# A change to a kernel

A Trainium2 kernel in raw Bass. Each change is traced through the code before it is run; then its result is given, and at the end why.

## The inputs

From the reference program:

~~~python
D_MODEL = 1024
BATCH = 1
SEQ = 512
DEPTH = 2
DEC_BATCH = 8
DEC_SEQ = 1
PAST_LEN = 4096
PAGE_SIZE = 128
MLA_HEADS = 8
Q_RANK = 384
KV_RANK = 256
NOPE_DIM = 64
ROPE_DIM = 32
V_DIM = 64
MLA_WIDTH = MLA_HEADS * V_DIM
ROPE_THETA = 10000.0
Q_BLOCK = 128
GMLP_GROUPS = 8
GMLP_CHUNK = 128
GMLP_WIDTH = 512
GMLP_GDIM = GMLP_WIDTH // GMLP_GROUPS
GLA_HEADS = 4
GLA_DK = 64
GLA_DV = 128
GLA_KW = GLA_HEADS * GLA_DK
GLA_VW = GLA_HEADS * GLA_DV
GLA_GATE_RANK = 16
GLA_TAU = 16.0
GLA_CHUNK = 64
N_BRANCH = 3
D_FF = ((8 * D_MODEL // 3 + 255) // 256) * 256
IN_SPLITS = (Q_RANK, KV_RANK, ROPE_DIM, GMLP_WIDTH, GMLP_WIDTH, GLA_KW, GLA_KW, GLA_VW,
             GLA_GATE_RANK, GLA_VW, N_BRANCH * D_MODEL)
D_IN = sum(IN_SPLITS)
kernel_name = 'hybrid_mla_gmlp_gla_decoder_step'
~~~

The reference program's inputs, by name, type and shape:

~~~text
x_prompt: float32 [1, 512, 1024]
x_sample: float32 [8, 1, 1024]
cache_ckv: float32 [2, 320, 128, 256]
cache_krope: float32 [2, 320, 128, 32]
state_gla: float32 [2, 8, 4, 64, 128]
page_table: int32 [8, 32]
g_mix: float32 [2, 1024]
w_in: float32 [2, 1024, 6320]
g_q: float32 [2, 384]
w_uq: float32 [2, 384, 8, 96]
g_kv: float32 [2, 256]
w_uk: float32 [2, 256, 8, 64]
w_uv: float32 [2, 256, 8, 64]
g_v: float32 [2, 512]
b_v: float32 [2, 512]
w_s: float32 [2, 8, 128, 128]
b_s: float32 [2, 8, 128]
w_a2: float32 [2, 16, 256]
b_a: float32 [2, 256]
g_gla: float32 [2, 128]
w_pa: float32 [2, 512, 1024]
w_pb: float32 [2, 512, 1024]
w_pc: float32 [2, 512, 1024]
w_o: float32 [2, 1024, 1024]
g_ffn: float32 [2, 1024]
w_gu: float32 [2, 1024, 5632]
w_down: float32 [2, 2816, 1024]
g_final: float32 [1024]
~~~

## The kernel

This version passes the check below. Parts that the changes do not touch are left out, as marked.

~~~python
import numpy as np
from contextlib import ExitStack
import concourse.bass as bass
from concourse import mybir
F32, F32R, BF16, I32 = mybir.dt.float32, mybir.dt.float32r, mybir.dt.bfloat16, mybir.dt.int32
ALU, ACT, AX = mybir.AluOpType, mybir.ActivationFunctionType, mybir.AxisListType
D, TP, TS, DEPTH, DEC = 1024, 512, 8, 2, 8
T, HT = TP + TS, (TP + TS) // 2
KD = D // 128
PAGE, NPG = 128, 32
H, QR, KVR, NOPE, ROPE = 8, 384, 256, 64, 32
GW, GH, GV = 512, 4, 128
DFF = 2816
KF = DFF // 128
C_Q, C_KV, C_KR, C_U, C_V = 0, 384, 640, 672, 1184
C_GQ, C_GK, C_GV, C_GA, C_GG, C_GATE = 1696, 1952, 2208, 2720, 2736, 3248
SC = float((NOPE + ROPE) ** -0.5)
NEG = -1e30
LEVELS = [16, 8, 4, 2, 1, 32, 64]
POFF = {3: 0, 0: 512, 2: 640, 1: 1024}
TOFF = {0: 0, 1: 512, 3: 896, 2: 1024}
G_MIX, G_Q, G_KV, G_V, B_V, B_A, G_GLA, G_FFN, G_FIN = 0, 8, 11, 13, 17, 21, 23, 24, 32
RAW_RING, W_RING, AHEAD = 5, 3, 2
K_SLOTS, V_SLOTS = 3, 6
KCOL = 2 * PAGE + PAGE * ROPE // 128
KEY_FILLERS = ("gg00", "gg01", "gq0", "gk0", "gv00", "gv01", "gq1", "gk1", "gv10", "gv11", "gg10", "gg11")
KEYS_FIRST = 2
# ... lines 28 to 39 stand in the diff
    inv = np.power(np.float32(10000.0), -np.arange(16, dtype=np.float32) * np.float32(2.0) / np.float32(32.0)).astype(np.float32)
    ang = (pos[None, :] * inv[:, None]).astype(np.float32)
    cos, sin = np.cos(ang), np.sin(ang)
    cos2, sin2 = np.concatenate([cos, cos]), np.concatenate([-sin, sin])
    one = np.ones((64, T), np.float32)
    rot = np.concatenate([one, cos2, sin2, cos2, sin2, one, one[:32], cos2, sin2, one[:32]])
    rot = rot.reshape(3, 128, T).transpose(1, 0, 2).reshape(128, 3 * T)
    i = np.arange(128)
    ident = np.eye(128)
    neg = np.where(i[None, :] <= i[:, None], 0.0, NEG)
    tri = (i[:, None] <= i[None, :]).astype(np.float32)
    row, col = i[:, None] % 32, np.arange(32)[None, :]
    lev = [(row // L + 1 == col // L) & (col // L % 2 == 1) for L in LEVELS[:5]] + [row == col]
    lev = np.stack(lev, 1).reshape(128, -1)
    fold = np.zeros((128, 2, 4, ROPE))
    for d in range(32):
        for half in (0, 32):
            fold[64 + half + d, 0, :, d] = 1.0
            fold[half + d, 1, :, d] = 1.0
    row, col = i[:, None], i[None, :] % 32
    foldk = ((row == 32 + col) | (row == 64 + col)).astype(np.float32)
    new = np.full((128, 8), NEG)
    pick = np.zeros((128, 2))
    for p in range(128):
        g = p % 32 // 8
        if g < 2:
            new[p, 4 * g + p // 32] = 0.0
            pick[p, g] = 1.0
    parts = {"rot": rot, "ident": ident, "neg": neg, "tri": tri, "lev": lev,
             "fold": fold.reshape(128, 256), "foldk": foldk, "new": np.concatenate([new, pick], 1)}
    return {"c_" + k: np.ascontiguousarray(v, np.float32) for k, v in parts.items()}
def gain_columns(v):
    names = ("g_mix", "g_q", "g_kv", "g_v", "b_v", "b_a", "g_gla", "g_ffn")
    per_layer = [v[n].reshape(DEPTH, -1, 128) for n in names]
    last = np.stack([v["g_final"].reshape(-1, 128)] * DEPTH)
    return np.ascontiguousarray(np.concatenate(per_layer + [last], axis=1).transpose(0, 2, 1))
def spatial_rows(v):
    bias = v["b_s"].reshape(DEPTH, 4, 2, 128).transpose(0, 2, 1, 3).reshape(DEPTH, 2, 512)
    first = v["w_s"][:, :, 0, 0].reshape(DEPTH, 4, 2).transpose(0, 2, 1)
    return np.ascontiguousarray(np.repeat(np.concatenate([bias, first], axis=2), 64, axis=1))
def host_slab(name, v, l):
    def rows(w, k0, nk, cols):
        return w[l][128 * k0:128 * (k0 + nk), cols].reshape(nk, 128, -1).transpose(1, 0, 2).reshape(128, -1)
    def block(c, m=128):
        return np.arange(c, c + m)
    if name == "kg":
        d, low_rank = np.arange(32), C_GA + np.arange(32) % 16
        return rows(v["w_in"], 0, 8, np.concatenate([low_rank, C_KR + d, C_KR + (d + 16) % 32, low_rank]))
    if name == "uv":
        return rows(v["w_uv"], 0, 2, block(0, 512))
    if name[:2] == "uk":
        return rows(v["w_uk"], 0, 2, block(128 * int(name[2])))
    if name[0] == "q":
        d, swapped = np.arange(32), (np.arange(32) + 16) % 32
        h = int(name[1])
        parts = [np.arange(64), 64 + d, 64 + swapped] if h % 2 == 0 else [64 + d, 64 + swapped, np.arange(64)]
        return rows(v["w_uq"], 0, 3, 96 * h + np.concatenate(parts))
    if name[0] == "P":
        return rows(v[("w_pa", "w_pb", "w_pc")[int(name[1])]], 0, 4, block(128 * int(name[2])))
    if name[:2] == "wo":
        return rows(v["w_o"], 0, 8, block(128 * int(name[2])))
    if name[:2] in ("gt", "up"):
        return rows(v["w_gu"], 0, 8, block((DFF if name[:2] == "up" else 0) + 128 * int(name[2:])))
    if name[:2] == "dn":
        i = int(name[3])
        return rows(v["w_down"], 8 * i, min(8, KF - 8 * i), block(128 * int(name[2])))
    if name[:2] == "gv":
        c = C_GV + (2 * int(name[2]) + int(name[3])) * 128
    elif name[:2] == "gg":
        c = C_GG + (2 * int(name[2]) + int(name[3])) * 128
    elif name[:3] == "ckv":
        c = C_KV + int(name[3]) * 128
    elif name[:2] in ("cq", "gq", "gk"):
        c = {"cq": C_Q, "gq": C_GQ, "gk": C_GK}[name[:2]] + int(name[2]) * 128
    elif name[0] == "g":
        c = C_GATE + int(name[1]) * D + int(name[2]) * 128
    else:
# ... lines 117 to 126 left out
def laid_out(v):
# ... lines 128 to 138 left out
    out["cache_keys"] = np.ascontiguousarray(np.concatenate([latent, roped], axis=-1))
    out["cache_vals"] = v["cache_ckv"]
    uk = v["w_uk"].reshape(DEPTH, KVR, 4, 128).transpose(0, 2, 3, 1)
# ... lines 142 to 149 left out
class Signals:
# ... lines 151 to 161 left out
    def mark(self, key, event=None, by=1):
        sem = self.sem(key)
        self.count[key] += by
        self.last = (key, self.count[key])
        if event is not None:
            layer = -1 if event.split()[0] in ("raw", "whi", "wlo") else self.layer
            assert (layer, event) not in self.at, event
            self.at[layer, event] = self.last
        return sem, by
    def same(self, event, other):
        self.at[self.layer, event] = self.at[self.layer, other]
    def upto(self, event, layer=None):
        if not self.known:
            return self.sem("pages_loaded"), 16
        layer = self.layer if layer is None else layer
        key, value = self.known[layer, event] if (layer, event) in self.known else self.known[-1, event]
        return self.sem(key), value
# ... lines 179 to 181 left out
def plan():
    groups, slabs, narrow = [], [], set()
    def lin(*names):
        for n in names:
            groups.append(n)
            slabs.append((n, n))
    lin("ckv0")
    groups.append("n1")
    lin("ckv1", "kg")
    groups.append("nkv")
    lin("cq0")
    groups.append("kf")
    lin("cq1", "cq2")
    groups.extend(["nq", "v01", "v23", "smpT"])
    slabs.append(("uv", "v23"))
    def key(j):
        groups.append(f"k{j}")
        slabs.append((f"uk{j}", f"k{j}"))
    def scores(h):
        groups.extend([f"s{h}a", f"s{h}b"])
# ... lines 202 to 206 left out
    for h in range(8):
        if h < 7:
            scores(h + 1)
        if h:
            groups.append(f"o{h - 1}")
        groups.append(f"pt{h}a")
        if h in PROMPT_FILLERS:
            lin(PROMPT_FILLERS[h])
        else:
            groups.extend({4: ["bm"], 5: ["ql"], 7: ["bv", "Sn"]}[h])
        if h % 2 == 0 and h < 6:
            key((h + 2) // 2)
        groups.append(f"pt{h}b")
        if h + 3 < 8:
            lin(f"q{h + 3}")
    groups.extend(["K0", "o7"])
    wide = len(groups)
    for n, name in enumerate(KEY_FILLERS):
        lin(name)
        groups.extend(f"K{w // 4}" for w in range(KEY_START[n], KEY_START[n + 1]) if w % 4 == 0)
        if n == 1:
            groups.extend(["vt01", "vt23"])
        if n == 3:
            groups.extend([f"mx{i}" for i in range(4)])
    groups.extend(["at", "as"])
    lin("g10")
    groups.extend(["pn", "pt0n", "O"])
    for c in range(8):
        if c < 7:
            groups.append(f"pt{c + 1}n")
        if c == 2:
            groups.append("bb")
# ... lines 239 to 241 left out
    groups.extend(["Vt0", "Vt1", "D0", "D1", "Ot"])
    lin("g01")
    between = (["oh", "Ks0"], ["P00", "Us0"], ["Ks1", "g02", "os0"], ["P01", "Us1"], ["g03", "os1"], ["P02"], ["g04"])
    for n, names in enumerate(between):
        groups.extend([f"L{2 * n}", f"L{2 * n + 1}"])
        for name in names:
            (lin if name[0] in "gP" else groups.append)(name)
    groups.extend(["Kt0", "Kt1"])
    lin("P03")
    groups.extend(["U0", "U1"])
    lin("g05")
    groups.append("oc0")
    lin("P04")
    groups.extend(["no00", "no01", "oc1"])
    lin("g06")
    groups.extend(["no10", "no11"])
# ... lines 258 to 263 left out
    for f in range(KF):
        lin(f"gt{f}")
        if f == 0:
            groups.append("n2")
        lin(f"up{f}")
    for m in range(8):
        groups.append(f"dn{m}")
        slabs.extend((f"dn{m}{i}", f"dn{m}") for i in range(3))
# ... lines 272 to 283 left out
def places(groups, narrow):
    at, before, held, turn = {}, {}, {}, 0
    first, used = {}, [-3, -3, -2, -2, -4, -4, -1, -1]
    for n, g in enumerate(groups):
# ... lines 288 to 297 left out
        elif g in ("mx1", "mx3"):
# ... lines 299 to 312 left out
        before[g] = sorted({held[b] for b in banks if b in held}, key=groups.index)
# ... lines 314 to 330 left out
def trunk(nc, a, known):
    groups, slabs, narrow = plan()
    first_bank, before, ahead = places(groups, narrow)
# ... lines 334 to 336 left out
    with stack:
        S = Signals(nc, stack, known)
        mark, upto, own = S.mark, S.upto, S.own
        cursor = [(nc.sbuf_base + 31) // 32 * 32]
        top = [0]
        def sb(name, shape, dt=F32):
            size = int(np.prod(shape[1:])) * mybir.dt.size(dt)
            t = nc.alloc_sbuf_tensor_at(name, shape, dt, offset=cursor[0])
            cursor[0] += (size + 31) // 32 * 32
            top[0] = max(top[0], cursor[0])
            return t
# ... lines 348 to 352 left out
        cursor[0] = raw_at
        wl = [sb(f"wl{i}", [128, 1024], F32R) for i in range(RAW_RING)]
        wh = [sb(f"wh{i}", [128, 1024], F32R) for i in range(W_RING)]
        sq_at = cursor[0]
        sq = [sb(f"sq{i}", [128, T]) for i in range(2)]
        yr = [sb(f"yr{i}", [128, T]) for i in range(2)]
        var_at = cursor[0]
# ... lines 360 to 372 left out
        cursor[0] = x_at
        brh[1], brl[1] = sb("hbh", [128, 4, T], F32R), sb("hbl", [128, 4, T], F32R)
        cursor[0] = x_at
        brh[0], brl[0] = sb("hah", [128, 4, T], F32R), sb("hal", [128, 4, T], F32R)
        cursor[0] = fixed
        oa = sb("oa", [128, 4, TP])
        kx_most = sb("kx_most", [128, 7, KCOL])
        mix_at = fixed + 16640
        cursor[0] = mix_at
        macc = sb("macc", [128, KD, T])
        after_acc = cursor[0]
        cursor[0] = mix_at
# ... lines 385 to 390 left out
        assert cursor[0] <= after_acc
        cursor[0] = after_acc
# ... lines 393 to 396 left out
        cursor[0] = sample_at
# ... lines 398 to 418 left out
        cursor[0] = mix_at
        wukT = sb("wukT", [128, 4, 2, 128])
        cursor[0] = mix_at + 4160
        kx_last = sb("kx_last", [128, 1, KCOL])
        cursor[0] = mix_at + 6240
        vtok = sb("vtok", [128, 4, 512])
        assert cursor[0] <= after_acc
        cursor[0] = tail_at
        wsT = sb("wsT", [128, 8, 128])
        bsb, w00 = sb("bsb", [128, 4, 128]), sb("w00", [128, 4])
        cursor[0] = tail_at
# ... lines 430 to 432 left out
        cursor[0] = sample_at
        wuvf = sb("wuvf", [128, 2, 512])
        Oacc, OT = sb("Oacc", [128, KVR]), sb("OT", [128, 2, 128])
        assert cursor[0] <= queries_at
        cursor[0] = queries_at
        qlz = sb("qlz", [128, 6, DEC, 32])
        ring_at = cursor[0]
        kpg = [sb(f"kpg{i}", [128, 4, 2, KCOL]) for i in range(K_SLOTS)]
        after_ring = cursor[0]
        assert ring_at + 4 * 8 * KCOL <= after_queries and cursor[0] <= after_heads
        cursor[0] = ring_at
        vpg = [sb(f"vpg{i}", [128, 4, KVR]) for i in range(V_SLOTS)]
        pT = [sb("pT0", [128, 4, 128])]
        pTn = sb("pTn", [8, 128])
        assert cursor[0] <= after_ring
        cursor[0] = queries_at
        vpg.append(sb("vpg6", [128, 4, KVR]))
        cursor[0] = mix_at + 4 * 2080
        vpg.extend(sb(f"vpg{i}", [128, 4, KVR]) for i in (7, 8))
        assert cursor[0] <= after_acc
        cursor[0] = after_ring
        scs = sb("scs", [128, NPG * PAGE])
        gqb_at = cursor[0]
        pT.append(sb("pT1", [128, 4, 128]))
        ysm = sb("ysm", [128, 4, TS])
        sgs = [sb(f"sg{i}", [128, 2, T]) for i in range(2)]
        efs, ebl = sb("efs", [128, 2, TS]), sb("ebl", [128, 2, 4])
        mxs, lc = sb("mxs", [128, 9]), sb("lc", [128, 9])
        nms, rec = sb("nms", [128, 2]), sb("rec", [128, 4])
        wa2 = sb("wa2", [17, 256])
        zsm = sb("zsm", [128, 2, 2 * TS])
        assert cursor[0] <= tail_at, (cursor[0], tail_at)
        cursor[0] = fixed
        gqs = [sb(f"gq{i}", [128, T]) for i in range(2)]
        gks = [sb(f"gk{i}", [128, T]) for i in range(2)]
        gvs = [sb(f"gv{i}", [128, 2, T]) for i in range(2)]
        assert cursor[0] <= mix_at
        cursor[0] = after_acc
        brh[2], brl[2] = sb("hch", [128, 4, T], F32R), sb("hcl", [128, 4, T], F32R)
        after_c = cursor[0]
        cursor[0] = sq_at
        ztok, stok = sb("ztok", [128, 4, 256]), sb("stok", [128, 4, 256])
        assert cursor[0] <= var_at
        cursor[0] = sq_at
        kvs = sb("kvs", [8, 3, 128])
        cursor[0] = var_at
        bts = [sb(f"bt{p}", [128, TP]) for p in range(2)]
        assert cursor[0] <= var_at + 4160
        cursor[0] = queries_at
        S0, S1 = sb("S0", [128, DEC, 128]), sb("S1", [128, DEC, 128])
        assert cursor[0] <= after_c
        cursor[0] = after_c
        Vts = [sb(f"Vt{p}", [128, 4, 2, 128]) for p in range(2)]
        cursor[0] += 2 * 4096
        kbts = [sb(f"kbt{p}", [128, 4, 128]) for p in range(2)]
        assert cursor[0] <= after_ring
        cursor[0] -= 2 * 4096 + 2 * 2048
        Ksel = sb("Ksel", [8, DEC, 128])
        cursor[0] -= 4096
        ATs = [sb(f"AT{p}", [128, 2, 4, 128]) for p in range(2)]
        cursor[0] = after_ring
        dds = [sb(f"dd{i}", [128, TP]) for i in range(3)]
        zzs = [sb(f"zz{i}", [128, TP]) for i in range(4)]
        ATd = [sb(f"ATd{p}", [128, 2, 4, 32]) for p in range(2)]
        assert cursor[0] <= after_ring + 16384
        cursor[0] -= 4096 + 2048
        hv, hr = [var, sb("hv1", [128, T])], [rs0, sb("hr1", [128, T])]
        cursor[0] = ring_at + 4 * 1024 * V_SLOTS
        assert after_c + 5 * 4096 <= cursor[0]
        Salls = [sb("Sall0", [128, 5, 128])]
        cursor[0] = after_ring
        Salls.append(sb("Sall1", [128, 5, 128]))
        cursor[0] = gqb_at
        gqb = sb("gqb", [128, 2, DEC, 2])
        cursor[0] = mix_at
        mh = sb("mh", [128, KD, T], F32R)
        cursor[0] = after_c
        ml = sb("ml", [128, KD, T], F32R)
# ... lines 511 to 516 stand in the diff
            return PS[:, first_bank[g] + b, :]
        def pair(g, n=HT):
            s = first_bank[g]
            return PS[:, s:s + 2, 0:n]
        def halves(ap):
            return ap.rearrange("p (a b) -> p a b", a=2)
        def rows(w, l, k0, nk, c0, m):
            return w[bass.ds(l, 1), k0 * 128:(k0 + nk) * 128, c0:c0 + m].rearrange("a (k p) m -> p (a k) m", p=128)
        slab_at = np.concatenate([[0], np.cumsum([slab_columns(n) for n, _ in slabs])]).tolist()
        def slab(name, hi):
            nk = nk_of(name)
            i, n = S.layer * NS + si[name], slab_columns(name)
            return (wh[i % W_RING][:, 0:n] if hi else wl[i % RAW_RING][:, 0:n]).rearrange("p (k m) -> p k m", k=nk)
        def wait_slab_used(eng, who, i):
            l, i = i // NS, i % NS
            name, last = slabs[i]
            is_last = i + 1 >= NS or slabs[i + 1][1] != last
# ... lines 534 to 545 stand in the diff
            return [(slice(0, 1), kx_most[:, 6:7, :]), (slice(1, 2), kx_last[:, :, :])]
        def load_slab(act, g):
            last = S.last
            l, i = g // NS, g % NS
            n = slab_columns(slabs[i][0])
            act.dma_start(raw[g % RAW_RING][:, 0:n], a["wpack"][bass.ds(l, 1), :, slab_at[i]:slab_at[i] + n].rearrange("a p m -> p (a m)")).then_inc(*mark(f"raw_loaded{g % RAW_RING}", f"raw {g}", 16))
            S.last = last
        pool_pages = a["cache_keys"].shape[1]
        def page_numbers(engine, u):
            return nc.values_load_multi_w_load_instructions(
                ptab[0:1, 8 * u:8 * u + 8], engines=[engine], min_val=0, max_val=pool_pages - 1,
                skip_runtime_bounds_check_because="the table was clamped to the pool on the chip")[1]
        block = stack.enter_context(nc.Block())
        @block.vector
        def _(dve):
            S.last = None
            S.enter(-1)
            split = [0]
            def weights(i):
                while split[0] <= min(max(S.layer, 0) * NS + i + AHEAD, DEPTH * NS - 1):
                    k = split[0]
                    n = slab_columns(slabs[k % NS][0])
                    s = k % RAW_RING
                    dve.wait_ge(*upto(f"whi {k}"))
                    dve.tensor_tensor(wl[s][:, 0:n], raw[s][:, 0:n], wh[k % W_RING][:, 0:n].bitcast(F32), ALU.subtract).then_inc(*mark("w_low_ready", f"wlo {k}"))
                    split[0] += 1
            def lo(name, pieces):
                dve.wait_ge(*upto(f"hi {name}"))
                for n, (dst, src, high) in enumerate(pieces):
                    ins = dve.tensor_tensor(dst, src, high.bitcast(F32), ALU.subtract)
                    if n == len(pieces) - 1:
                        ins.then_inc(*mark("low_ready", f"lo {name}"))
            def rsqrt(c, width, eps, out):
                dve.wait_ge(*upto(f"pe {c}"))
                dve.wait_ge(*own())
                dve.tensor_scalar(halves(var[:, :]), pair(c), 1.0 / width, eps, ALU.mult, ALU.add).then_inc(*mark("var_ready", f"free {c}"))
                dve.wait_ge(*upto(f"rs0 {c}"))
                dve.wait_ge(*own())
                dve.scalar_tensor_tensor(var[:, :], var[:, :], -0.5, rs0[:, :], ALU.mult, ALU.mult).then_inc(*mark("dve_step"))
                dve.wait_ge(*own())
                dve.tensor_tensor(var[:, :], var[:, :], rs0[:, :], ALU.mult).then_inc(*mark("dve_step"))
                dve.wait_ge(*own())
                dve.scalar_tensor_tensor(out[:, :], var[:, :], 1.5, rs0[:, :], ALU.add, ALU.mult).then_inc(*mark("dve_step", f"root {c}"))
                dve.wait_ge(*own())
            ycount = [0]
            def ynext():
                ycount[0] += 1
                return yr[(ycount[0] - 1) % 2]
            def normed(n, src, gain, dh, dl, prefix, place=None):
                pend = []
                for k in range(n):
                    y = place(k) if place else ynext()[:, :]
                    if k < 2:
                        dve.wait_ge(*own())
                    else:
                        dve.wait_ge(*upto(f"lo {prefix}{k - 2}"))
                    dve.scalar_tensor_tensor(y, src(k), gn[:, gain + k:gain + k + 1], var[:, :], ALU.mult, ALU.mult).then_inc(*mark("value_ready", f"y {prefix}{k}"))
                    pend.append((k, y))
                    if len(pend) == 2:
                        kk, yy = pend.pop(0)
                        lo(f"{prefix}{kk}", [(dl[:, kk, :], yy, dh[:, kk, :])])
                for kk, yy in pend:
                    lo(f"{prefix}{kk}", [(dl[:, kk, :], yy, dh[:, kk, :])])
            def evac(g, dst, src, e=None):
                dve.wait_ge(*upto(f"pe {g}"))
                dve.tensor_copy(dst, src).then_inc(*mark("dve_evac", e or f"free {g}"))
            def scaled_row(x, k, gain, prefix, layer):
                y = ynext()
                dve.wait_ge(*own())
                dve.tensor_scalar(y[:, :], x[:, k, :], gn[:, gain + k:gain + k + 1], None, ALU.mult).then_inc(*mark("value_ready", f"y {prefix}{k}"))
                return y
            dve.memset(ones[:, :], 1.0).then_inc(*mark("setup_step"))
            dve.wait_ge(*own())
            dve.memset(ga[:, :], 1.0)
            dve.memset(one1[:, :], 1.0).then_inc(*mark("setup_step", "ones"))
            for k in range(8):
                dve.wait_ge(*upto(f"hi h{k}"))
# ... lines 623 to 640 left out
            for l in range(DEPTH):
# ... lines 642 to 655 left out
                rsqrt("nkv", KVR, 1e-6, var)
# ... lines 657 to 682 left out
                    dve.tensor_tensor(halves(y[:, :]), pair(f"q{h}"), halves(rot[:, e, :]), ALU.mult).then_inc(*mark("value_ready", f"y q{h}"))
# ... lines 684 to 687 left out
                def keys(j):
# ... lines 689 to 702 left out
                    dve.tensor_scalar(nmx[e][:, :], mx[e][:, :], -SC, None, ALU.mult).then_inc(*mark("value_ready", f"nmx {h}"))
# ... lines 704 to 728 left out
                def latent_queries():
                    dve.wait_ge(*upto("pe q7"))
                    dve.wait_ge(*upto("pe k3"))
# ... lines 732 to 744 left out
                keys(0)
# ... lines 746 to 750 left out
                for h in range(8):
# ... lines 752 to 758 left out
                    if h % 2 == 0 and h < 6:
                        keys((h + 2) // 2)
# ... lines 761 to 772 left out
                dve.tensor_tensor(wsT[:, :, :], wsT[:, :, :], tri[:, :].unsqueeze(1).broadcast_to([128, 8, 128]), ALU.mult).then_inc(*mark("value_ready", "wsT"))
# ... lines 774 to 784 left out
                def spatial():
                    dve.wait_ge(*upto("u scaled"))
                    pend = []
                    for i in range(4):
# ... lines 789 to 797 left out
                        dve.tensor_tensor(y[:, :], y[:, :], uf[:, i, :], ALU.mult).then_inc(*mark("value_ready", f"y hb{i}"))
                        pend.append((i, y))
# ... lines 800 to 803 left out
                for n, name in enumerate(KEY_FILLERS):
# ... lines 805 to 813 left out
                    else:
                        p, e = int(name[2]), int(name[-1])
                        if name == "gv00":
                            dve.wait_ge(*upto("read K11"))
# ... lines 818 to 835 left out
                dve.tensor_scalar(nms[:, 1:2], nms[:, 0:1], -SC, None, ALU.mult).then_inc(*mark("value_ready", "nms"))
                def gate(j, m):
                    dve.wait_ge(*upto(f"pe g{j}{m}"))
                    dve.wait_ge(*own())
                    if (j, m) == (1, 0):
                        dve.wait_ge(*upto("lo hb3"))
# ... lines 842 to 867 left out
                        dve.tensor_tensor(dv[:, :, 1, :], bv[:, :, 1, :], ref, ALU.subtract).then_inc(*mark("value_ready", f"D {i}"))
# ... lines 869 to 889 left out
                for c in range(8):
                    if c:
                        gate(1, c)
                    if c < 7:
                        if c:
                            dve.wait_ge(*upto(f"read V{8 * c - 1}"))
# ... lines 896 to 899 left out
                        dve.tensor_tensor(zsm[:, 0, :], zsm[:, 0, :], zsm[:, 1, :], ALU.subtract).then_inc(*mark("value_ready", "lf"))
# ... lines 901 to 1042 left out
                    dve.tensor_tensor(y[:, :], y[:, :], sgs[p][:, e, :], ALU.mult).then_inc(*mark("value_ready", f"y hc{p}{e}"))
# ... lines 1044 to 1076 left out
                    dve.tensor_tensor(y[:, :], macc[:, m, :], gtmp[:, :], ALU.add).then_inc(*mark("value_ready", f"y mix{m}"))
# ... lines 1078 to 1119 left out
                    dve.tensor_tensor(halves(y[:, :]), pair(f"up{f}"), halves(fsig[f % 2][:, :]), ALU.mult).then_inc(*mark("value_ready", f"y ff{f}"))
# ... lines 1121 to 1140 left out
            for b in range(2):
                c = slice(HT * b, HT * b + HT)
                dve.wait_ge(*upto(f"pe dn7 half {b}"))
                dve.tensor_tensor(xT[:, 7, c], bank("dn7", b)[:, 0:HT], xT[:, 7, c], ALU.add).then_inc(*mark("last_row", f"last row {b}"))
# ... lines 1145 to 1544 left out
        def _(pe):
# ... lines 1546 to 1548 left out
            def begin(g):
                assert groups[done_groups[0]] == g, (g, groups[done_groups[0]])
# ... lines 1551 to 1560 left out
            def linear(g, parts, xh, xl, c0=0, full=T, ready=None, within={}):
# ... lines 1562 to 1564 left out
                for n in parts:
# ... lines 1566 to 1579 left out
                    if n != parts[-1]:
                        ins.then_inc(*mark("slab_read", f"read {n}"))
# ... lines 1582 to 1610 left out
            for l in range(DEPTH):
# ... lines 1612 to 1768 left out
                def keys(w):
# ... lines 1770 to 1774 left out
                    pe.wait_ge(*upto(f"keys {w}"))
# ... lines 1776 to 1780 left out
                    for t in range(4):
                        for bj in range(4):
                            for q, pages in key_pages(w, bj):
                                ins = pe.matmul(out[32 * bj:32 * bj + 32, q, 32 * t:32 * t + 32], qlz[:, 2 + t, 4 * g + bj, :],
                                                pages[:, :, 2 * PAGE:KCOL], start=False, stop=(g, t) == (1, 3) and q.stop == 2)
                    if w % 4 < 3:
                        ins.then_inc(*mark("keys_read", f"read K{w}"))
                    else:
                        ins.then_inc(*mark("group_ready", f"pe K{n}"))
                        S.same(f"read K{w}", f"pe K{n}")
# ... lines 1791 to 1796 left out
                def values(col):
                    c = col // 4
                    pe.wait_ge(*upto(f"free pt{c}n"))
                    for g in range(2):
                        u = 2 * col + g
                        pe.wait_ge(*upto(f"values {u}"))
                        for bj in range(4):
                            r = slice(32 * bj, 32 * bj + 32)
                            ins = pe.matmul(bank("O")[r, 256 * g:256 * g + 256], pT[c % 2][:, col % 4, r],
                                            vpg[VALUE_SLOT[u]][:, bj, :], start=False, stop=u == 63)
                        if u < 63:
                            ins.then_inc(*mark("values_read", f"read V{u}"))
# ... lines 1809 to 1832 left out
                for unit in range(KEYS_FIRST):
                    keys(unit)
                pv(7)
                for n, name in enumerate(KEY_FILLERS):
                    begin(name)
                    pe.wait_ge(*upto(f"wlo {l * NS + si[name]}"))
                    for k in range(8):
# ... lines 1840 to 1845 left out
                        if k in KEY_STEPS[n]:
                            keys(KEY_START[n] + KEY_STEPS[n].index(k))
# ... lines 1848 to 1880 left out
                for c in range(8):
# ... lines 1882 to 1892 left out
                    pe.wait_ge(*upto("lo hb3"))
# ... lines 1894 to 2044 left out
                    linear(f"wo{m}", [f"wo{m}"], mh, ml, ready=None if m else "lo mix")
                for f in range(KF):
                    linear(f"gt{f}", [f"gt{f}"], hh, hl, ready=None if f else "lo f")
                    if f == 0:
                        begin("n2")
                        row_sum("n2", lambda b: bank("n2", b)[:, 0:HT], "n2", l)
                    linear(f"up{f}", [f"up{f}"], hh, hl)
                for m in range(8 if l + 1 < DEPTH else 7):
                    linear(f"dn{m}", [f"dn{m}{i}" for i in range(3)], fh, fl, ready=None if m else "lo ff")
            def last_sum(b, tile, stop):
                return pe.matmul(PS[:, 6 + b, 0:HT], ones[:, :], tile[:, HT * b:HT * b + HT], start=not stop, stop=stop)
            begin("dn7")
            for b in range(2):
                c = slice(HT * b, HT * b + HT)
                for f in range(KF):
                    n = f"dn7{f // 8}"
                    if b == 0 and f % 8 == 0:
                        pe.wait_ge(*upto(f"wlo {l * NS + si[n]}"))
                    ins = passes(bank("dn7", b)[:, 0:HT], [slab(n, True)[:, f % 8, :], slab(n, False)[:, f % 8, :]],
                                 [fh[:, f, c], fl[:, f, c]], f, f == 0, f == KF - 1)
                    if f == KF - 1:
                        ins.then_inc(*mark("group_ready", f"pe dn7 half {b}"))
                    if (b, f) == (1, 1):
                        for held in sorted({g for g in groups if first_bank[g] in (6, 7)}, key=groups.index)[-1:]:
                            pe.wait_ge(*upto(last_read(held)))
                        pe.wait_ge(*upto("added nx6"))
                        for half in range(2):
                            last_sum(half, rs, False)
                    if (b, f) == (1, 3):
                        pe.wait_ge(*upto("last square 0"))
                        last_sum(0, sq[1], True).then_inc(*mark("group_ready", "pe nx 0"))
            pe.wait_ge(*upto("last square 1"))
            last_sum(1, sq[1], True).then_inc(*mark("group_ready", "pe nx 1"))
        @block.sync
        def _(sp):
            S.last = None
            S.enter(-1)
            S.enter(0)
            sp.dma_start(gn[:, :], a["gains"][0:1, :, :].rearrange("a p c -> p (a c)")).then_inc(*mark("x_loaded0", "ld gains", 16))
            S.enter(-1)
            for k in range(8):
                sp.dma_start(xT[:, k, :], a["x_t"][:, k, :]).then_inc(*mark(f"x_loaded{k}", f"x in {k}", 16))
            sp.dma_start(ident[:, :], a["c_ident"]).then_inc(*mark("ident_loaded", "ld ident", 16))
            sp.dma_start(P0[:, 0:128], a["c_neg"]).then_inc(*mark("neg_loaded", "ld neg", 16))
            sp.dma_start(ptab[:, :], a["page_order"]).then_inc(*mark("pages_loaded", "ptab", 16))
            sp.dma_start(tri[:, :], a["c_tri"]).then_inc(*mark("new_loaded", None, 16))
            sp.dma_start(lev[:, :, :], a["c_lev"].rearrange("p (a b) -> p a b", a=6)).then_inc(*mark("new_loaded", None, 16))
            sp.dma_start(newm[:, :], a["c_new"]).then_inc(*mark("new_loaded", "ld new", 16))
            for l in range(DEPTH):
                S.enter(l)
                if l:
                    sp.wait_ge(*upto("y f7", l - 1))
                    sp.dma_start(gn[:, :], a["gains"][bass.ds(l, 1), :, :].rearrange("a p c -> p (a c)")).then_inc(*mark("gains_loaded", "ld gains", 16))
                    sp.wait_ge(*upto("pe dn7", l - 1))
                sp.dma_start(rot[:, :, :], a["c_rot"][:, 0:2 * T].rearrange("p (a t) -> p a t", a=2)).then_inc(*mark("rot_loaded", None, 16))
                sp.dma_start(rotk[:, :], a["c_rot"][:, 2 * T:3 * T]).then_inc(*mark("rot_loaded", None, 16))
                sp.dma_start(foldk[:, :], a["c_foldk"]).then_inc(*mark("rot_loaded", "ld rot", 16))
                if l:
                    sp.wait_ge(*upto("free dn7", l - 1))
                else:
                    for k in range(8):
                        sp.wait_ge(*upto(f"x in {k}"))
                    sp.wait_ge(*upto("pe ckv0"))
                sp.dma_start(a["x_keep"], xT[:, :, :]).then_inc(*mark("x_kept", "x kept", 16))
                sp.dma_start(wsT[:, :, :], a["w_sT"][bass.ds(l, 1), :, :, :].rearrange("a s g t -> s (a g) t")).then_inc(*mark("ws_loaded", None, 16))
                sp.dma_start(bsb[:, :, :], a["spatial"][bass.ds(l, 1), :, 0:512].rearrange("a p (g t) -> p (a g) t", g=4)).then_inc(*mark("ws_loaded", None, 16))
                sp.dma_start(w00[:, :], a["spatial"][bass.ds(l, 1), :, 512:516].rearrange("a p c -> p (a c)")).then_inc(*mark("ws_loaded", "ld ws", 16))
                sp.wait_ge(*upto("y ckvn1"))
                sp.dma_start(a["new_ckv_prompt"][bass.ds(l, 1), :, :, :].rearrange("a p k t -> p (a k) t"), ckvf[:, :, 0:TP]).then_inc(*mark("ckv_stored", "out ckv", 16))
                sp.wait_ge(*upto("krot"))
                sp.dma_start(a["new_krope_prompt"][bass.ds(l, 1), :, :].rearrange("a p t -> p (a t)"), krot[0:32, 0:TP]).then_inc(*mark("kr_stored", "out kr", 16))
                sp.wait_ge(*upto("free smpT"))
                sp.dma_start(a["new_ckv_sample"][bass.ds(l, 1), :, 0, :].rearrange("a b r -> b (a r)"), smp[:, 0:256]).then_inc(*mark("smp_stored", None, 16))
                sp.dma_start(a["new_krope_sample"][bass.ds(l, 1), :, 0, :].rearrange("a b r -> b (a r)"), smp[:, 256:288]).then_inc(*mark("smp_stored", "out smp", 16))
                sp.wait_ge(*upto("out ckv"))
                sp.wait_ge(*upto("out kr"))
                sp.wait_ge(*upto("lo krot"))
# ... lines 2122 to 2138 stand in the diff
                    if KEY_HOLDER[w] is not None:
                        sp.wait_ge(*upto(f"read K{KEY_HOLDER[w]}"))
                    for q in range(2):
                        for bj in range(4):
                            sp.dma_start(key_page(w, bj, q),
                                         a["cache_keys"][bass.ds(l, 1), bass.ds(numbers[4 * q + bj], 1), :, :].rearrange("a n p c -> p (a n c)")).then_inc(
                                *mark(f"keys_loaded{KEY_SLOT[w]}", f"keys {w}" if q and bj == 3 else None, 16))
                    if i == 5:
                        sp.wait_ge(*upto("vn"))
                        sp.dma_start(a["new_gmlp_v_sample"][bass.ds(l, 1), :, :, :].rearrange("a p k b -> p (a k) b"), vf[:, :, TP:T]).then_inc(*mark("vs_stored", "out vs", 16))
                for i in range(16):
                    numbers = page_numbers(mybir.EngineType.SP, 2 * i)
                    for q in range(2):
                        u = 4 * i + 2 * q
                        sp.wait_ge(*upto(SLOT_LEFT[VALUE_SLOT[u]] if VALUE_HOLDER[u] is None else f"read V{VALUE_HOLDER[u]}"))
                        for bj in range(4):
                            sp.dma_start(vpg[VALUE_SLOT[u]][:, bj, :],
                                         a["cache_vals"][bass.ds(l, 1), bass.ds(numbers[4 * q + bj], 1), :, :].rearrange("a n p r -> p (a n r)")).then_inc(
                                *mark(f"values_loaded{VALUE_SLOT[u]}", f"values {u}" if bj == 3 else None, 16))
                sp.dma_start(wuvf[:, :, :], a["w_uv"][bass.ds(l, 1), :, :].rearrange("a (k p) m -> p (a k) m", p=128)).then_inc(*mark("wuvf_loaded", "ld wuvf", 16))
                sp.wait_ge(*upto("pe P17"))
                sp.dma_start(brl[0][:, :, 0:TP].bitcast(F32), a["ha_keep"]).then_inc(*mark("ha_back", "ha back", 16))
                sp.wait_ge(*upto("read V61"))
                sp.dma_start(S0[:, :, :], a["state_gla"][bass.ds(l, 1), :, 0:2, :, :].rearrange("a b h k v -> (a h k) b v")).then_inc(*mark("s0_loaded", "S0 0", 16))
                for p in range(2):
                    sp.wait_ge(*upto(f"free Us{p}"))
                    sp.dma_start(a["new_gla_sample"][bass.ds(l, 1), :, 2 * p:2 * p + 2, :, :].rearrange("a b h k v -> (a h k) b v"), S1[:, :, :]).then_inc(*mark("gla_s_stored", f"out S1 {p}", 16))
                    if p == 0:
                        sp.dma_start(S0[:, :, :], a["state_gla"][bass.ds(l, 1), :, 2:4, :, :].rearrange("a b h k v -> (a h k) b v")).then_inc(*mark("s0_loaded", "S0 1", 16))
                for p in range(2):
                    sp.wait_ge(*upto(f"free U{p}"))
                    sp.dma_start(a["new_gla_prompt"][bass.ds(l, 1), 0, 2 * p:2 * p + 2, :, :].rearrange("a h k v -> (a h k) v"), Salls[p][:, 4, :]).then_inc(*mark("gla_stored", f"out Sall {p}", 16))
                sp.wait_ge(*upto("pe P07"))
                sp.dma_start(xT[:, :, :], a["x_keep"]).then_inc(*mark("x_back", "x back", 16))
                sp.wait_ge(*upto("out smp"))
                sp.wait_ge(*upto("out vs"))
                sp.wait_ge(*upto("out S1 1"))
                sp.wait_ge(*upto("out Sall 1"))
            for b in range(2):
                c = slice(HT * b, HT * b + HT)
                for k0, k1 in ((0, 2), (2, 4), (4, 6), (6, 8)):
                    sp.wait_ge(*upto(f"y out {b}{k1 - 1}"))
                    sp.dma_start(a["y_t"][:, k0:k1, c], xT[:, k0:k1, c]).then_inc(*mark("y_stored", None, 16))
            sp.wait_ge(S.sem("y_stored"), 128)
        @block.gpsimd
        def _(pool):
            S.enter(-1)
            pool.wait_ge(*upto("pages clamped"))
            for l in range(DEPTH):
# ... lines 2188 to 2193 stand in the diff
                    pool.tensor_tensor(vf[:, k, :], vf[:, k, :], rs[:, :], ALU.mult).then_inc(*mark("pool_step"))
                    if k == 0:
# ... lines 2196 to 2210 stand in the diff
                        for bj in range(4):
                            pool.dma_start(key_page(w, bj, q),
                                           a["cache_keys"][bass.ds(l, 1), bass.ds(numbers[4 * q + bj], 1), :, :].rearrange("a n p c -> p (a n c)")).then_inc(
                                *mark(f"keys_too_loaded{KEY_SLOT[w]}", f"keys {w}" if q and bj == 3 else None, 16))
                for i in range(16):
                    numbers = page_numbers(mybir.EngineType.Pool, 2 * i + 1)
                    for q in range(2):
                        u = 4 * i + 2 * q + 1
                        pool.wait_ge(*upto(SLOT_LEFT[VALUE_SLOT[u]] if VALUE_HOLDER[u] is None else f"read V{VALUE_HOLDER[u]}"))
                        for bj in range(4):
                            pool.dma_start(vpg[VALUE_SLOT[u]][:, bj, :],
                                           a["cache_vals"][bass.ds(l, 1), bass.ds(numbers[4 * q + bj], 1), :, :].rearrange("a n p r -> p (a n r)")).then_inc(
                                *mark(f"values_too_loaded{VALUE_SLOT[u]}", f"values {u}" if bj == 3 else None, 16))
                pool.wait_ge(*upto("pe Us1"))
                for p in range(2):
                    ins = pool.memset(ATs[p][:, :, :, :], 0.0)
                ins.then_inc(*mark("blocks_cleared", "AT empty"))
                pool.wait_ge(*upto("values 63"))
    return S.at
_INS = ["x_prompt", "x_sample", "cache_ckv", "cache_krope", "state_gla", "page_table", "g_mix", "w_in", "g_q", "w_uq",
        "g_kv", "w_uk", "w_uv", "g_v", "b_v", "w_s", "b_s", "w_a2", "b_a", "g_gla", "w_pa", "w_pb", "w_pc", "w_o",
        "g_ffn", "w_gu", "w_down", "g_final"]
_OUTS = [("y_t", (128, KD, T)), ("new_ckv_prompt", (DEPTH, 128, 2, TP)), ("new_krope_prompt", (DEPTH, ROPE, TP)),
         ("new_gla_prompt", (DEPTH, 1, GH, 64, GV)), ("new_ckv_sample", (DEPTH, DEC, 1, KVR)),
         ("new_krope_sample", (DEPTH, DEC, 1, ROPE)), ("new_gla_sample", (DEPTH, DEC, GH, 64, GV)),
         ("new_gmlp_v_sample", (DEPTH, 128, 4, DEC))]
def kernel(**inputs):
    import numpy as _np
    import concourse.bacc as _bacc
    from concourse import mybir as _mybir
    from concourse.bass_utils import run_bass_kernel_spmd as _run
    arrays = {}
    for name in _INS:
        v = _np.ascontiguousarray(inputs[name])
        arrays[name] = v
# ... lines 2246 to 2252 stand in the diff
            a[n] = nc.dram_tensor(f"out_{n}", shape, _mybir.dt.float32, kind="ExternalOutput").ap()
        a["ha_keep"] = nc.dram_tensor("ha_keep", (128, 4, TP), _mybir.dt.float32, kind="Internal").ap()
        a["x_keep"] = nc.dram_tensor("x_keep", (128, KD, T), _mybir.dt.float32, kind="Internal").ap()
        known = trunk(nc, a, known)
    r = _run(nc, [{f"in_{n}": v for n, v in arrays.items()}], core_ids=[0])
    o = {n: _np.asarray(r.results[0][f"out_{n}"]) for n, _ in _OUTS}
    y = o["y_t"].transpose(2, 1, 0).reshape(T, D)
    ckv = o["new_ckv_prompt"].transpose(0, 3, 2, 1).reshape(DEPTH, 1, TP, KVR)
    kr = o["new_krope_prompt"].transpose(0, 2, 1).reshape(DEPTH, 1, TP, ROPE)
    vs = o["new_gmlp_v_sample"].transpose(0, 3, 2, 1).reshape(DEPTH, DEC, 1, GW)
    return (y[None, 0:TP], y[TP:, None], ckv, kr, o["new_gla_prompt"], o["new_ckv_sample"], o["new_krope_sample"],
            o["new_gla_sample"], vs)
~~~

## The check

Each version is built for the chip and then run in the instruction-level simulator with its race detector on. The run must end, and the outputs must be finite and agree with the reference within bounds. A version can fail by a data race, a semaphore race, a deadlock, NaN or inf, wrong values, a read of memory that it has not written, or a refusal by the build. The simulator fills memory that was never written with NaN and refuses most reads of bytes that still belong to an earlier tile. The race detector takes semaphore waits and drains, with what follows from them, as order. Queue order serves between TensorE's matmuls and transposes, except in the row-tile case below; on another engine it does not order a compute instruction's write after an earlier compute instruction's read, whatever the distance. It also counts as data races, when nothing orders them, two engines on one PSUM bank and 32-partition quadrant, reads included; two matmuls from different row tiles of one tiling mode into one bank and quadrant; and two Pool instructions in which different Q7 cores both read or both write the same 16 partitions, the cores being counted from each operand's start partition. A wait on an engine's compute instruction covers its earlier compute instructions. Most reads of SBUF or PSUM bytes last written under another tensor's name are refused, padding included.

## Change 1, to the kernel above

~~~diff
--- before.py
+++ after.py
@@ -28,12 +28,13 @@
 KEY_STEPS = [(2, 5, 7) if n % 2 == 1 else (3, 7) for n in range(len(KEY_FILLERS))]
 KEY_START = [KEYS_FIRST + sum(len(s) for s in KEY_STEPS[:n]) for n in range(len(KEY_FILLERS) + 1)]
 KEYS_DONE = {next(n for n in range(len(KEY_FILLERS)) if KEY_START[n + 1] >= 4 * k + 4): k for k in range(8)}
-KEY_SLOT = [w % 4 if w < 12 else (w - 12) % K_SLOTS for w in range(32)]
+KEY_SLOT = [4, 3, 0, 1, 2, 4, 0, 3, 1, 2, 4, 3] + [0, 1, 2, 4] * 5
 KEY_HOLDER = [max((v for v in range(w) if KEY_SLOT[v] == KEY_SLOT[w]), default=None) for w in range(32)]
-FIRST_SLOTS, LATER_SLOTS = (7, 8, 5, 0, 1, 2, 3, 4, 6), (5, 0, 1, 2, 3, 4, 6)
-VALUE_SLOT = [FIRST_SLOTS[u % 9] if u < 27 else LATER_SLOTS[(u - 27) % 7] for u in range(64)]
+FIRST_SLOTS, LATER_SLOTS = (7, 8, 11, 0, 1, 2, 3, 4, 5, 6, 9, 10), (11, 0, 1, 2, 3, 4, 5, 6, 9, 10)
+VALUE_SLOT = [FIRST_SLOTS[u % 12] if u < 36 else LATER_SLOTS[(u - 36) % 10] for u in range(64)]
 VALUE_HOLDER = [max((v for v in range(u) if VALUE_SLOT[v] == VALUE_SLOT[u]), default=None) for u in range(64)]
-SLOT_LEFT = {7: "pe mx3", 8: "pe mx3", 5: "read K29", 0: "read K30", 1: "read K30", 2: "read K31", 3: "read K31", 4: "read K31", 6: "read K31"}
+SLOT_LEFT = {7: "pe mx3", 8: "pe mx3", 11: "lo hb3", 0: "read K28", 1: "read K28", 2: "read K29", 3: "read K29",
+             4: "read K30", 5: "read K30", 6: "read K31", 9: "read K31", 10: "read K31"}
 PROMPT_FILLERS = {0: "v3", 1: "u0", 2: "u1", 3: "u2", 6: "u3"}
 def constants():
     pos = np.concatenate([np.arange(TP), np.full(TS, NPG * PAGE)]).astype(np.float32)
@@ -511,6 +512,13 @@
         cursor[0] = fixed
         fh, fl = sb("fh", [128, KF, T], F32R), sb("fl", [128, KF, T], F32R)
         fsig = [sb(f"fsig{i}", [128, T]) for i in range(2)]
+        ky_at = cursor[0] = top[0]
+        kpg.extend([None, sb("ky", [128, 4, 2, KCOL])])
+        cursor[0] = ky_at
+        vpg.extend(sb(f"vpg{i}", [128, 4, KVR]) for i in (9, 10))
+        cursor[0] = sq_at + 2 * 2080
+        vpg.append(sb("vpg11", [128, 4, KVR]))
+        assert cursor[0] <= var_at
         assert top[0] <= nc.sbuf_usable_end, (top[0], nc.sbuf_usable_end)
         PS = stack.enter_context(nc.psum_tensor("PS", [128, 8, 512], F32))
         def bank(g, b=0):
@@ -534,12 +542,12 @@
             eng.wait_ge(*upto(f"pe {last}" if is_last else f"read {name}", l))
         def key_page(w, bj, q):
             s = KEY_SLOT[w]
-            if s < K_SLOTS:
+            if s != K_SLOTS:
                 return kpg[s][:, bj, q, :]
             return kx_most[:, 2 * bj + q, :] if 2 * bj + q < 7 else kx_last[:, 0, :]
         def key_pages(w, bj):
             s = KEY_SLOT[w]
-            if s < K_SLOTS:
+            if s != K_SLOTS:
                 return [(slice(0, 2), kpg[s][:, bj, :, :])]
             if bj < 3:
                 return [(slice(0, 2), kx_most[:, 2 * bj:2 * bj + 2, :])]
@@ -2122,17 +2130,18 @@
                 sp.wait_ge(*upto("kn"))
                 sp.dma_start(wukT[:, :, :, :], a["w_ukT"][bass.ds(l, 1), :, :].rearrange("a p (m k c) -> p (a m) k c", k=2, m=4)).then_inc(*mark("wuk_loaded", None, 16))
                 sp.dma_start(fold[:, :, :], a["c_fold"].rearrange("p (a b) -> p a b", a=2)).then_inc(*mark("wuk_loaded", "ld wukT", 16))
-                sp.wait_ge(*upto("pe q7"))
-                sp.wait_ge(*upto("pe k3"))
                 sp.wait_ge(*upto("pages clamped"))
                 for i in range(16):
                     numbers = page_numbers(mybir.EngineType.SP, 2 * i)
                     w = 2 * i
                     if i == 1:
+                        sp.wait_ge(*upto("pe q7"))
+                        sp.wait_ge(*upto("pe k3"))
+                    if i == 2:
                         sp.wait_ge(*upto("free o5"))
                         sp.dma_start(a["ha_keep"][:, 0:3, :], oa[:, 0:3, :]).then_inc(*mark("ha_kept", None, 16))
                         sp.wait_ge(*upto("pe s7b"))
-                    if i == 3:
+                    if i == 4:
                         sp.wait_ge(*upto("free o7"))
                         sp.dma_start(wa2[:, :], a["w_a2"][bass.ds(l, 1), :, :].rearrange("a r c -> r (a c)")).then_inc(*mark("wa2_loaded", "ld wa2", 16))
                         sp.dma_start(a["ha_keep"][:, 3:4, :], oa[:, 3:4, :]).then_inc(*mark("ha_kept", "ha kept", 16))
@@ -2188,6 +2197,13 @@
                 S.enter(l)
                 S.last = None
                 pool.wait_ge(*upto("pe nq"))
+                if l:
+                    pool.wait_ge(*upto("pe dn7", l - 1))
+                numbers = page_numbers(mybir.EngineType.Pool, 1)
+                for p in range(7):
+                    pool.dma_start(key_page(1, p // 2, p % 2),
+                                   a["cache_keys"][bass.ds(l, 1), bass.ds(numbers[4 * (p % 2) + p // 2], 1), :, :].rearrange("a n p c -> p (a n c)")).then_inc(
+                        *mark("keys_too_loaded3", None, 16))
                 pool.wait_ge(*upto("root n1"))
                 for k in range(4):
                     pool.wait_ge(*upto(f"free v{k}"))
@@ -2196,15 +2212,18 @@
                         continue
                     pool.wait_ge(*own())
                     pool.tensor_tensor(sq[0][:, :], vf[:, 0, :] if k == 1 else sq[0][:, :], vf[:, k, :], ALU.add).then_inc(*mark("pool_step", "v summed" if k == 3 else None))
-                pool.wait_ge(*upto("pe q7"))
-                pool.wait_ge(*upto("pe k3"))
                 pool.wait_ge(*upto("out kr"))
                 pool.wait_ge(*upto("lo krot"))
                 pool.wait_ge(*upto("kn"))
-                for w in [3, 1] + list(range(5, 32, 2)):
+                numbers = page_numbers(mybir.EngineType.Pool, 1)
+                pool.dma_start(key_page(1, 3, 1),
+                               a["cache_keys"][bass.ds(l, 1), bass.ds(numbers[7], 1), :, :].rearrange("a n p c -> p (a n c)")).then_inc(
+                    *mark("keys_too_loaded3", "keys 1", 16))
+                pool.wait_ge(*upto("pe q7"))
+                pool.wait_ge(*upto("pe k3"))
+                pool.wait_ge(*upto("pe s7b"))
+                for w in range(3, 32, 2):
                     numbers = page_numbers(mybir.EngineType.Pool, w)
-                    if w == 1:
-                        pool.wait_ge(*upto("pe s7b"))
                     if KEY_HOLDER[w] is not None:
                         pool.wait_ge(*upto(f"read K{KEY_HOLDER[w]}"))
                     for q in range(2):
@@ -2246,7 +2265,7 @@
     arrays = laid_out(arrays)
     known = {}
     for _ in range(2):
-        nc = _bacc.Bacc("TRN2", target_bir_lowering=False, num_devices=1, dynamic_dma_scratch_size=8192)
+        nc = _bacc.Bacc("TRN2", target_bir_lowering=False, num_devices=1, dynamic_dma_scratch_size=4096)
         a = {n: nc.dram_tensor(f"in_{n}", v.shape, _mybir.dt.from_np(v.dtype), kind="ExternalInput").ap()
              for n, v in arrays.items()}
         for n, shape in _OUTS:
~~~

### Trace

1. The diff, in order.
- Tables: `KEY_SLOT` gains slot 4 and a new order. `VALUE_SLOT` goes to cycles of 12 and 10. `SLOT_LEFT` gains 9, 10, 11.
- Allocation: `ky` and `vpg9`, `vpg10` at the old top; `vpg11` at `sq_at + 2 * 2080`.
- `key_page`, `key_pages`: the test becomes `s != K_SLOTS`.
- SP: the `pe q7`, `pe k3` waits move to i=1, the `ha_keep` blocks to i=2 and i=4.
- Pool: seven pages of unit 1 go early, the eighth later; `pe s7b` precedes the loop.
- `dynamic_dma_scratch_size` 8192 becomes 4096.

2. Key slots by hand: w=0→4, 1→3, 2→0, 3→1, 4→2, 5→4, 6→0, 7→3, 8→1, 9→2, 10→4, 11→3, 12→0, then 28→0, 29→1, 30→2, 31→4. The length is 12+20=32. Holders: 5 after 0, 6 after 2, 7 after 1, 8 after 3, 9 after 4, 10 after 5, 11 after 7, 12 after 6, 31 after 27. Each reload waits `read K{holder}`. The list is `kpg[0..2]`, None, `ky`, so slot 4 gives `ky` and slot 3 still gives `kx`.

3. Can a key semaphore be met by different loads? SP marks `keys_loaded{slot}` and Pool `keys_too_loaded{slot}`. Unit 1 makes seven increments of 16 and then the eighth, so `keys 1` stands at 128, the full total. The Trainium skill's DMA page says only the full count means landed; here all eight are needed. The next use of that semaphore, w=7, waits `read K1`. Closed.

4. First use of the ring memory. One slot is 4·2·288·4 = 9216 bytes. The assertion puts slot 0 inside the query area, with slots 1 and 2 running on toward the heads. w=2 (slot 0) follows `pe q7` and `pe k3`; w=3 (slot 1) and w=4 (slot 2) follow `pe s7b`. w=0 uses `ky`, above every other buffer except `vpg9` and `vpg10`; in layer 1 SP has waited `pe dn7` of layer 0, after all value matmuls. These are ordered.

5. Early `kx_most`: it spans fixed+8192 to fixed+16256. In layer 1 `fh` lies there, and Pool waits `pe dn7`. The pages are p=0..6, numbers 4·(p%2)+p//2, matching index 2·bj+q. The eighth uses numbers[7] and `kx_last`, after `out kr`, `lo krot`, `kn`. No printed line shows a conflict.

6. Does the later `ha_keep` make a cycle? SP at i=3 (w=6) waits `read K2`. PE issues K2 in filler gg00 at k=3, and oa is first reused at gq0, filler 2. The i=4 block comes before w=8's own wait on `read K3`. `wa2` is wanted by later gate work. `read K11` for gv00 still names the last kx unit, 11. Nothing needed for K2 is seen to wait on `ha kept`, so no cycle appears.

7. Value slots over the ring, 4096 bytes each. vpg0 is 0..4096 and vpg1 ..8192, both in kpg0 (K28). vpg2 8192..12288 touches kpg0 and kpg1 (K29). vpg3 is in kpg1 (K29). vpg4 16384..20480 crosses 18432 into kpg2 (K30); vpg5 is in kpg2 (K30). vpg6 lies on `qlz`, vpg9 and vpg10 on `ky` (8192 of 9216 bytes), all K31. Every `SLOT_LEFT` entry matches. Parity: even u takes 7, 11, 1, 3, 5, 9 and odd u 8, 0, 2, 4, 6, 10; the later cycle keeps the parity, and u=63 takes index 27%10=7, slot 6. Each reload waits its holder's read.

8. vpg11. It covers sq_at+4160 to sq_at+8256, below var_at at 8320. `yr0` and `yr1` are there, and `lo hb3` is the last low part made from them before the gates. But the same area has another tenant: `ztok, stok = sb("ztok", [128, 4, 256]), sb("stok", [128, 4, 256])` from `sq_at`. Each is 4096 bytes: ztok 0..4096, stok 4096..8192. So stok and vpg11 share sq_at+4160..8192, 4032 bytes per partition.

9. When is stok live against vpg11? u=2 takes slot 11, then u=14, 26, 36, 46, 56. u=2 is read by PE at column 1, inside c=0; the last at column 28, inside c=7. ztok and stok hold 512 tokens by 256 key channels, the shape of the GLA decays. The group `at` stands after all fillers, and `bb` at c=2. The sample counterpart, `zsm[:, 0, :] - zsm[:, 1, :]` into `lf`, stands in the same c loop. If stok is the second term of the token decays, it is written after `pe at` and read before `bb`, during c=0..2. The writing lines themselves are left out.

10. Could a printed wait keep the two apart? SP's only gate for u=2 is `lo hb3`, which comes in the spatial part; u=14 waits `read V2`. No wait on a stok read is added on SP, and the diff adds no wait on DVE or ACT for V2. PE reads vpg11 after `values 2`, with nothing to stop stok's writer between. With the inferred lifetime, DMA writes and stok accesses are unordered over 4032 bytes.

11. Space: growth is 9216 bytes above top against 4096 released from scratch. The old top is not printed, so the total cannot be formed; the builder asserts it. The Trainium skill does not say how small the Pool ring may be; Pool's row loads are contiguous runs of 1152 or 1024 bytes.

12. Weighing: key slots, counts, ring overlays and the moved waits close. The fault is the alias of vpg11 with stok during the value loop, guarded only by `lo hb3`. The byte overlap is certain, the lifetime inferred from groups and shapes. The forecast is a data race there; the space total is a smaller doubt.

Verdict before the run: it fails with a data race (chance of passing: 40 in 100).

### Result

The version failed with a data race.

~~~text
RaceCondition: Single-core race (core 0)
WRITE(stok_177) without proper synchronization with prior op WRITE(vpg11_213) that updates values_loaded11 to 16, but this WRITE only waited on values_loaded11 >= 0. The prior op is SDMA packets on HWDGE queue of SP (qSPDynamicHW) engines 0,1,2,3,4,5,6,7,8,9,10,11,12,13,14,15 (#164 on engine 0).
Prior Instruction I-26447 :  SP DMACopy out=[dt.float32@vpg11_213_set:[[1024, 128], [1, 256]], R64[SP_bcreg0_lo:SP_bcreg0_hi]] in=[dt.float32@in_cache_vals_set:R[SP_tmp_26445][[256, 128], [1, 256]], R64[SP_bcreg0_lo:SP_bcreg0_hi]] queue=qSPDynamicHW mode=Copy oob_is_err=True cce_op=AluOpType.bypass single_packet=False ant_dge_precooked=True  update:S[values_loaded11]+=16
Current Instruction I-4078 : ACT Activation wait:S[value_ready]>=43 out=[dt.float32@stok_177_set:[[1024, 128], [1, 1024]]] in=[dt.float32@PS_set+1024:[[4096, 128], [1, 1024]], 0, 1, 0] func=ActivationFunctionType.Abs  update:S[act_evac]++1
~~~

## Trying a fix

Steps 8 to 10 found it: ACT's `stok_177` write lacks a wait on SP's `vpg11_213` load, `values_loaded11` 16. Dropping slot 11 avoids guessing at stok's lifetime. A second slip goes too: `u=63` fills `vpg6`, yet S0's load waits only `read V61`.

~~~diff
--- before.py
+++ after.py
@@ -31,8 +31,8 @@
 KEY_SLOT = [4, 3, 0, 1, 2, 4, 0, 3, 1, 2, 4, 3] + [0, 1, 2, 4] * 5
 KEY_HOLDER = [max((v for v in range(w) if KEY_SLOT[v] == KEY_SLOT[w]), default=None) for w in range(32)]
-FIRST_SLOTS, LATER_SLOTS = (7, 8, 11, 0, 1, 2, 3, 4, 5, 6, 9, 10), (11, 0, 1, 2, 3, 4, 5, 6, 9, 10)
-VALUE_SLOT = [FIRST_SLOTS[u % 12] if u < 36 else LATER_SLOTS[(u - 36) % 10] for u in range(64)]
+FIRST_SLOTS, LATER_SLOTS = (7, 8, 0, 1, 2, 3, 4, 5, 6, 9, 10), (0, 1, 2, 3, 4, 5, 6, 9, 10)
+VALUE_SLOT = [FIRST_SLOTS[u % 11] if u < 33 else LATER_SLOTS[(u - 33) % 9] for u in range(64)]
 VALUE_HOLDER = [max((v for v in range(u) if VALUE_SLOT[v] == VALUE_SLOT[u]), default=None) for u in range(64)]
-SLOT_LEFT = {7: "pe mx3", 8: "pe mx3", 11: "lo hb3", 0: "read K28", 1: "read K28", 2: "read K29", 3: "read K29",
+SLOT_LEFT = {7: "pe mx3", 8: "pe mx3", 0: "read K28", 1: "read K28", 2: "read K29", 3: "read K29",
              4: "read K30", 5: "read K30", 6: "read K31", 9: "read K31", 10: "read K31"}
 PROMPT_FILLERS = {0: "v3", 1: "u0", 2: "u1", 3: "u2", 6: "u3"}
@@ -517,7 +517,4 @@
         cursor[0] = ky_at
         vpg.extend(sb(f"vpg{i}", [128, 4, KVR]) for i in (9, 10))
-        cursor[0] = sq_at + 2 * 2080
-        vpg.append(sb("vpg11", [128, 4, KVR]))
-        assert cursor[0] <= var_at
         assert top[0] <= nc.sbuf_usable_end, (top[0], nc.sbuf_usable_end)
         PS = stack.enter_context(nc.psum_tensor("PS", [128, 8, 512], F32))
~~~

No value page then touches `stok`. Cycles of 11 and 9 put slot 6 last at `u=57`, before `read V61`, and slots 7 and 8 last at 22 and 23, inside DVE's `read V23` wait ahead of `gate(1, 4)`. The space total is unchanged. Odd cycles make SP and Pool alternate on a slot, as 9 and 7 did, which needs more semaphores. Unprinted users of the ring's last reads remain the main doubt. Chance of passing: 77 in 100.

The patched version passed the check.

The passing run confirms that removing slot 11 cures the alias; the patched version was not run on a chip. It gives up that value buffer, leaving cycles of 11 and 9. The S0 change was not tested alone. "S0's load waits only `read V61`" is false: SP also waits `pe P17` first, and whether that covers u=63's read rests on left-out lines.

## Why change 1 failed

The rule comes from the message and the stated check: an ACT write after a DMA's write to shared bytes needs an order that rests on a semaphore wait. `lo hb3` protects the yr rows and says nothing of stok. Before the change no value slot was laid from `sq_at`.

A chip would be exposed too (not run): the DMA page gives the completion semaphore as the only ordering of landed data, and ACT does not wait for it. Either the decoder values or the stok data can be overwritten before being read.

The trace in hindsight. Step 8 decided it. Its 4032 bytes recount correctly, and step 9's trips (2, 14, 26, 36, 46, 56) do too.

Step 10, "SP's only gate for u=2 is `lo hb3`", is false, as is step 12's "guarded only by": SP has also passed `pe mx3` for u=0 and `read K26` for w=30. Neither covers stok. Step 3's "`keys 1` stands at 128" holds in layer 0 only; units 1, 7 and 11 add 384 per layer, so layer 1 needs 512.

Step 9's lifetime and its decay role rested on left-out lines. The message confirms a stok write unordered with the load, but not the `bb` bound. The build reached simulation, which settles the space doubt of step 11. The message names no second fault, but step 7 and step 12's "ring overlays" that "close" missed two checks. Change 1 puts u=24 and u=25 in slots 7 and 8, on `macc` rows 4 to 7, past the `read V23` wait that DVE makes ahead of `gate(1, 4)`; DVE's next wait on a value read, `read V31`, covers those two reads but comes after that gate, which itself waits `pe g14`, and whether `pe g14` covers them, and whether that gate writes there, stands in left-out lines. In the patched version those slots end at u=22 and u=23. `S0` also starts at `queries_at`, on `vpg6`, and SP loads it after `pe P17` and `read V61`, while change 1 puts u=63 in slot 6. `read V61` does not cover that last read, and whether `pe P17` does stands in left-out lines. In the patched version u=57 is the last use of slot 6, which `read V61` covers.

To carry over. When a prefetch buffer is laid over reused scratch, list every tenant of those bytes, from whatever base it was allocated, and check that each later writer, on whatever engine, is ordered after the prefetch and its readers, besides the prefetch being ordered after the previous tenant's last use.
